# A change to a kernel

A Trainium2 kernel in raw Bass. Each change is traced through the code before it is run; then its result is given, and at the end why.

## The inputs

From the reference program:

~~~python
D_MODEL = 1024
BATCH = 1
SEQ = 256
DEPTH = 1
MIX = D_MODEL // 2
GM_CHUNK = 128
GM_GROUPS = 4
GM_GW = MIX // GM_GROUPS
CONV_WIDTH = 4
LRU_BLOCKS = 8
LRU_BW = MIX // LRU_BLOCKS
LRU_C = 8.0
N_HEADS = 8
HEAD_DIM = MIX // N_HEADS
N_KV = 2
HPG = N_HEADS // N_KV
CMP_LEN = 32
CMP_STRIDE = 16
SLC_LEN = 64
SLC_TOPN = 8
WIN = 512
Q_BLOCK = 128
NSA_Q = N_HEADS * HEAD_DIM
NSA_KV = N_KV * HEAD_DIM
POOL_WINDOWS = (2, 4, 8, 16)
POOL_GROUPS = len(POOL_WINDOWS)
POOL_GW = MIX // POOL_GROUPS
N_BRANCH = 4
N_GROUPS = 4
EXPERTS_PER_GROUP = 4
N_EXPERTS = N_GROUPS * EXPERTS_PER_GROUP
EXPERT_TOPK = 2
D_EXPERT = D_MODEL // 2
EPS = 1e-6
NEG_INF = -1e30
FORCE_SCORE = 1e6
IN_SPLITS = (MIX, MIX, MIX, MIX, NSA_Q, 6 * NSA_KV, 3 * N_HEADS, MIX, N_BRANCH * D_MODEL)
N_IN = sum(IN_SPLITS)
_gather_bg = jax.vmap(jax.vmap(_gather_blocks))
DEPTH_2 = 2
CHUNK = 64
HEAD_DIM_2 = 64
NORM_EPS = 1e-6
D_RWKV = D_MODEL // 2
N_RWKV_HEADS = D_RWKV // HEAD_DIM_2
D_CONV = D_MODEL // 2
def setup_inputs(seed=0):
    out = dict(first_inputs(seed))
    for name, value in second_inputs(seed + 1).items():
        if name != "x":
            out[name + "_2"] = value
    return out
def setup_inputs(seed=0):
    import zlib
    import numpy as np
    out = dict(_drawn_inputs(seed))
    spreads = {}
    factors = {'gm_norm_g': 8.0,
     'gm_b': 2.703,
     'lru_ba': 8.0,
     'lru_bx': 8.0,
     'cmp_pe': 8.0,
     'pool_scale': 2.914,
     'router_b_expert': 4.842,
     'a_lnx_g_2': 4.844,
     'a_lnx_b_2': 3.607,
     'b_ln_g_2': 3.477,
     'b_ln_b_2': 3.665,
     'c_q_norm_g_2': 7.591,
     'c_k_norm_g_2': 8.0,
     'router_b_group': 8.0}
    for name, (base, spread) in spreads.items():
        noise = np.random.default_rng([zlib.crc32(name.encode()), seed]).standard_normal(out[name].shape)
        drawn = base * np.exp(spread * noise) if base else spread * noise
        out[name] = jnp.asarray(drawn.astype(out[name].dtype))
    for name, factor in factors.items():
        out[name] = (out[name] * factor).astype(out[name].dtype)
    return out
~~~

## The kernel

This version passes the check below. Parts that the changes do not touch are left out, as marked.

~~~python
import numpy as np
import concourse.bass as bass
from concourse import mybir
from contextlib import ExitStack
FP32 = mybir.dt.float32
BF16 = mybir.dt.bfloat16
F32R = mybir.dt.float32r
ACT = mybir.ActivationFunctionType
ALU = mybir.AluOpType
AX = mybir.AxisListType
P = 128
D = 1024
T = 256
KD = D // P
# ... lines 15 to 17 left out
UNIT = 2048
UC = UNIT // KD
SPLIT = 3
RING = 5
# ... lines 22 to 26 left out
N_CMP = 15
# ... lines 28 to 38 left out
ARENA = 26368
SIDES_2 = ["gu", "kk", "kn", "bo"] + ["f"] + [f"hs{n}" for n in range(8)]
SCALE = HD ** -0.5
N_GRP = 4
GRP_STEPS = N_EXP // N_GRP * D_EXP // UC
MOE_STEPS = N_GRP * GRP_STEPS
N_TILES = N_GRP + 1
# ... lines 46 to 51 stand in the diff
        table[name] = (at, width)
        at += width
# ... lines 54 to 72 left out
def constants():
# ... lines 74 to 91 left out
    first = (i[:, None] // 2 == i[None, :] // 2) & (i[:, None] < i[None, :])
# ... lines 93 to 106 left out
BRANCH = 8
SQUARE = 4
BR_ORDER = (0, 3, 2, 1)
FILL = [unit for n in BR_ORDER[:2] for unit in [("mg", 4 * n + j) for j in range(4)] + [("br", 2 * n), ("br", 2 * n + 1)]] + \
    [("mg", 4 * n + j) for n in (1, 2) for j in range(4)] + [("br", 2 * n + half) for n in BR_ORDER[2:] for half in range(2)]
ITEMS = [unit + (part,) for unit in FILL for part in range(2)]
# ... lines 113 to 115 left out
MG_ITEMS = [i for i, (kind, n, part) in enumerate(ITEMS) if kind == "mg" or n // 2 in SPLIT_BR]
# ... lines 117 to 128 left out
def gated_units(gate, up, down):
    g = gate.reshape(2, 4, P, -1, UC)
    u = up.reshape(2, 4, P, -1, UC)
    both = np.stack([g, u], 4).transpose(3, 0, 2, 1, 4, 5).reshape(-1, 2, P, UNIT)
# ... lines 133 to 137 left out
def step_units(gate, up, down):
    g = gate.reshape(2, 4, P, -1, UC)
    u = up.reshape(2, 4, P, -1, UC)
    both = np.stack([g, u], 4).transpose(3, 0, 2, 1, 4, 5).reshape(-1, 2, P, UNIT)
# ... lines 142 to 144 left out
def pack(parts, given):
    out = np.zeros((P, sum(w for _, w in parts)), np.float32)
    table, _ = offsets(parts)
# ... lines 148 to 158 left out
def lay_out(a):
    a = {k: np.asarray(v) for k, v in a.items()}
    w_in = a["w_in"][0]
    first = np.concatenate([w_in[:, :3328], w_in[:, 3352:]], 1)
# ... lines 163 to 216 left out
def build(nc, x, gains, stream, small_1, cmp_w1, small_2, consts, slots, out):
    extra = 3 * (SPARSE_STEPS - MOE_STEPS)
    n_units = stream.shape[0] + extra
    with ExitStack() as ctx:
# ... lines 221 to 223 left out
        def S(name):
            if name not in sems:
                sems[name] = ctx.enter_context(nc.semaphore("s_" + name))
            return sems[name]
        with nc.sbuf_tensor("ring_lo", [P, RING, UNIT], F32R) as ring_lo:
            pass
        ring = sb("ring", [P, RING, UNIT])
        con = sb("con", [P, W_C])
        with nc.sbuf_tensor("late_1", [P, DEAD_1], F32R) as late_1:
            pass
        sm1 = sb("sm1", [P, W_1])
        sm2 = sb("sm2", [P, W_2])
        X = sb("X", [P, TT, D])
        with nc.sbuf_tensor("cmp_area", [P, 2 * 32 * HD], FP32) as cmp_area:
# ... lines 238 to 249 stand in the diff
        tiny = sb("tiny", [P, 256])
        overflow = sb("overflow", [P, 1], mybir.dt.int32)
        with nc.sbuf_tensor("arena", [P, ARENA], FP32) as arena:
            pass
        with nc.sbuf_tensor("arena_r", [P, ARENA], F32R) as arena_r:
            pass
        w_a = sb("w_a", [P, SPLIT, 2, UNIT], F32R)
        with nc.sbuf_tensor("xg", [P, 2, 2, KD, P], F32R) as xg:
            pass
        with nc.sbuf_tensor("h_route", [P, KD, T], FP32) as h_route:
# ... lines 260 to 262 left out
        with nc.sbuf_tensor("hid_m", [P, 2, 2, 2, P], F32R) as hid_m, nc.sbuf_tensor("place_m", [P, N_GRP, T], F32R) as place_m:
            pass
        hid_2 = sb("hid_2", [P, 2, 2, 2, T], F32R)
        with nc.sbuf_tensor("y_2", [P, 2, D], F32R) as y_2:
            pass
        F = sb("F", [P, TT, D])
        with nc.sbuf_tensor("junk", [P, TT, 2 * D], BF16) as junk:
            pass
        with nc.sbuf_tensor("ST", [P, TT, N_SLOT], F32R) as ST, nc.sbuf_tensor("sil_m", [P, UC], FP32) as sil_m, \
                nc.sbuf_tensor("mid_m", [P, 2, UC], FP32) as mid_m:
            pass
        sil = sb("sil", [P, TT, UC])
        hid = sb("hid", [P, 2, TT, UC])
        spare = sb("spare", [P, D // 2])
        h_hi, h_lo = h_2[:, 0, :, :], h_2[:, 1, :, :]
        bank = [ctx.enter_context(nc.psum_tensor(f"bank{n}", [P, 512], FP32)) for n in range(8)]
# ... lines 279 to 288 left out
        def tiles(ap, n):
            return ap.rearrange("p (m t) -> p m t", m=n)
# ... lines 291 to 344 left out
        g_max, k_max, rank, slot, g_ofs, m1, m2, w1, w2, g_sum = (cut(2) for _ in range(10))
        g_exp, key, one_g, in_g, o1, o2, rest, tmp_8 = (tiles(cut(8), 2) for _ in range(8))
        before = cut(4)
# ... lines 348 to 405 left out
        ss_p, ss_n, rp, rn, ss_t = small(200, 4), small(204, 2), small(206, 2), small(208, 2), small(210, 2)
# ... lines 407 to 412 left out
        FULL, unit = {}, 0
# ... lines 414 to 431 left out
        D_UNITS = {"proj": 0, "w_out": PROJ_1 + BRANCH, "moe": PROJ_1 + BRANCH + SQUARE}
# ... lines 433 to 441 left out
        STEPS = {"moe": SPARSE_STEPS, "ffn0": FFN_STEPS, "ffn1": FFN_STEPS, "ffn2": FFN_STEPS, "ffn3": FFN_STEPS}
        GU0, SPLIT0, SLOT, PREV = {}, {}, {}, {}
# ... lines 444 to 469 left out
        LO = {}
# ... lines 471 to 475 left out
        RELEASE = dict(LO)
# ... lines 477 to 483 left out
        for unit in (FULL["vs"][1] - 1, FULL["vw"][1] - 1):
# ... lines 485 to 488 left out
        def w_slot(unit):
            s = SLOT[unit]
            return w_a[:, s, :, :] if s < SPLIT else w_b[:, s - SPLIT, :, :]
        def place_A(name, s):
            return 3 * s - 1 if s else 0
# ... lines 494 to 522 left out
        def ab_at(part):
            return len(MG_ITEMS) + len(OUT_HI) + len(AB_SPLIT) + AB_PARTS.index(part) + 1
        ab_hi, ab_lo = (tiles(arena_r[:, n * KD * T:(n + 1) * KD * T], KD) for n in range(2))
        def ab_split(n):
            i, unit = AB_SPLIT.index(n), FULL[f"ab{n}"][1] - 1
            at = (2 * KD * T, phase, phase + 5 * MT * T)[i]
            return unit, arena_r[:, at:at + UNIT], len(MG_ITEMS) + len(OUT_HI) + i + 1
# ... lines 530 to 535 stand in the diff
                return name, n
            return (FOLLOW[name], n - 3 * STEPS[name]) if name in FOLLOW else None
        TURN0, HI0, H32, n_turn, n_hi, n_32 = {}, {}, {}, 0, 0, 0
        for name in ("proj", "moe", "ffn0", "ab", "ffn1", "ffn2", "c", "ffn3"):
# ... lines 540 to 545 left out
        SUMS = {"moe": ("w_out", "add"), "ffn0": ("moe", "first"), "ab": ("ffn0", "half"), "ffn1": ("ab_out", "whole"),
                "ffn2": ("ffn1", "half"), "c": ("ffn2", "half"), "ffn3": ("c_out", "whole"), "end": ("ffn3", "half")}
        SIDE_BEFORE = {"moe": "wx1"}
        def turn_bank(name, t, half):
            return 4 + 2 * t + half if name == "moe" else 2 * t + half
        FIRST_SPLIT = {"moe": "moe", "ffn1": "ffn1", "ffn3": "ffn3"}
# ... lines 552 to 558 stand in the diff
            return half_sums(name, t) is not None or (SUMS[name][1] == "whole" and t == 1)
        def scaled_rows(name, t, half):
# ... lines 561 to 563 left out
        GAIN_POST = {name: len(NORMS) - 1 + n for n, name in enumerate(["ffn0"] + POSTS)}
        def sums_ready(name, t):
            of = SUMS[name][0]
            if name == "ffn0":
                return "scattered", last_scattered(t, 1)
# ... lines 569 to 574 stand in the diff
            wide = UNIT // k // 2
            src, low = (r[:, unit % RING, :].rearrange("p (k n) -> p k n", k=k)[:, :, part * wide:(part + 1) * wide] for r in (ring, ring_lo))
# ... lines 577 to 598 left out
        for steps in (("one_g", "rt_1", "rank_read", "rt_2", "w_6", "over_ok", "rc_ok"), ("gain_row", "lg_0", "lg_1", "ranked", "rc_full", "placed"),
                      ("rt_e", "rt_e", "place_ok"), ("lam_abs", "lam_u", "log_a", "e_ok"), ("w_half", "lam_z", "lam_l"),
                      ("f_abs", "f_one", "f_ratio"), ("f_exp", "f_log"), ("ln_conv", "ln_centered", "ln_scaled"), ("ln_mean", "ln_sq", "ln_root"),
                      ("biases", "shift_6", "gate_in", "shift_3")):
# ... lines 603 to 606 left out
        def _(sp):
            group = []
            def unit_at(u):
# ... lines 610 to 615 left out
                if not group:
                    sp.wait_ge(S("route_dve"), AT["over_ok"])
# ... lines 618 to 620 left out
            def load(u):
                if u >= RING:
                    name, count = RELEASE.get(u - RING, ("unit_used", u - RING + 1))
                    sp.wait_ge(S(name), count)
                sp.dma_start(ring[:, u % RING, :], unit_at(u)).then_inc(S(f"unit{u % RING}"), 16)
            def load_gain(row, place):
                sp.dma_start(G[:, place, :], gains[row:row + 1, :].to_broadcast([P, D])).then_inc(S(f"gain{place}"), 16)
            sp.dma_start(X[:, 0, :], x[0:P, :]).then_inc(S("x"), 16)
            sp.dma_start(X[:, 1, :], x[P:T, :]).then_inc(S("x2"), 16)
            for u in range(2):
                load(u)
            sp.dma_start(sm1[:, :], small_1[:, :]).then_inc(S("sm1"), 16)
            load(2)
            sp.dma_start(con[:, P:W_C], consts[:, P:W_C]).then_inc(S("con"), 16)
# ... lines 635 to 641 stand in the diff
                if u == D_UNITS["w_out"] + SQUARE - 1:
                    sp.wait_ge(S("y_b"), 1)
                    load_gain(NB["moe"], 1)
                if u in gain_at:
# ... lines 646 to 651 stand in the diff
                    if name != "moe":
                        sp.wait_ge(S("x_new"), 4 * (NB[name] - 1))
                        load_gain(GAIN_POST[name], 0)
                load(u)
                if u == D_UNITS["moe"]:
                    sp.dma_start(slot_no, slots[:, :]).then_inc(S("slot_no"), 16)
            for t in range(TT):
                for half in range(2):
                    d = slice(512 * half, 512 * half + 512)
                    sp.wait_ge(S("x_new"), new_rows("end", t, half))
                    sp.dma_start(out[t * P:(t + 1) * P, d], X[:, t, d]).then_inc(S("stored"), 16)
            sp.wait_ge(S("stored"), 64)
        @block.gpsimd
        def _(pool):
# ... lines 666 to 677 left out
            def post_power(name):
                kind = SUMS[name][1]
                for t in range(TT):
                    if kind in ("half", "whole"):
                        pool.wait_ge(S("ss_p"), 4 * POSTS.index(name) + 2 * t + 2)
# ... lines 683 to 691 left out
            def pre_power(name, t):
                pool.wait_ge(S("ss_n"), 2 * NB[name] + t + 1)
                if name in ("moe", "ab", "c"):
                    two_sums(rn[:, t:t + 1], ss_h, t, EPS).then_inc(S("rn"), 1)
                elif name == "ffn0":
                    link(power(rn[:, t:t + 1], ss_n[:, t:t + 1], EPS))
                    pool.tensor_tensor(rn[:, t:t + 1], rn[:, t:t + 1], rp[:, t:t + 1], ALU.mult).then_inc(S("rn"), 1)
                else:
                    power(rn[:, t:t + 1], ss_n[:, t:t + 1], EPS).then_inc(S("rn"), 1)
# ... lines 701 to 716 left out
            src, dst = win_a, win_b
            for m, w in enumerate(WINDOWS):
# ... lines 719 to 721 left out
                first = C("pool_n").rearrange("p (m t) -> p m t", m=4)[:, m, :]
# ... lines 723 to 727 left out
                src, dst = dst, src
# ... lines 729 to 740 left out
        def _(act):
# ... lines 742 to 746 left out
            def evac(name, dst, func, scale=1.0, wide=None):
# ... lines 748 to 755 left out
                else:
                    src = tiles(bank[5 + n % 2][:, 0:dst.shape[1] * wide], dst.shape[1])[:, :, 0:dst.shape[2]]
                act.activation(dst, src, func, scale=scale).then_inc(S("proj_free"), 1)
            def root_mean(name, scale=1.0 / D, eps=0, width=T):
                act.wait_ge(S("side_full"), SI[name] + 1)
                act.activation(rstd[:, 0:width], bank[7][:, 0:width], ACT.Sqrt, bias=C("eps")[:, eps:eps + 1], scale=scale)\
                   .then_inc(S("side_free"), 1)
# ... lines 763 to 768 stand in the diff
            def split_ahead(name, n, units):
                if n + 2 < units:
                    split(name, n + 2)
            def post_square(name, t, half):
                kind, at = SUMS[name][1], 4 * POSTS.index(name)
                if half == 0 and half_sums(name, t):
                    act.wait_ge(S("half_sums"), half_sums(name, t))
                elif half == 0 and by_half(name, t):
                    act.wait_ge(S("unit_used"), D_UNITS[SUMS[name][0]] + (3 if name == "ffn1" else 2))
# ... lines 778 to 781 left out
                act.activation(junk[:, t, 512 * half:512 * half + 512], sums[2 * t + half][:, :], ACT.Square,
                               scale=1.0 / 16 if kind == "half" else 1.0 / 32,
# ... lines 784 to 787 left out
            def post_moe():
                def route_half(t, half):
                    act.wait_ge(S("x_turned"), 4 * NB["moe"] + 2 * t + half + 1)
                    act.activation(h_route[:, 4 * half:4 * half + 4, t * P:(t + 1) * P], tiles(bank[turn_bank("moe", t, half)][:, :], 4),
                                   ACT.Copy).then_inc(S(("x_route", "x_route_2")[half]), 1)
# ... lines 793 to 799 left out
                high_half(0, 1).then_inc(S("f_hi"), 1)
# ... lines 801 to 806 left out
                high_half(1, 1).then_inc(S("f_hi"), 1)
# ... lines 808 to 836 left out
            def ab_high(n):
                unit, high, _ = ab_split(n)
# ... lines 839 to 905 left out
            def gate_split(m):
                unit, src, dst, _ = gate_half(m)
# ... lines 908 to 953 left out
            def exp(n):
# ... lines 955 to 958 left out
                for t in range(TT):
                    if slot_of(n)[1] == 0:
                        dst, src = p_cmp[:, b, t * P:t * P + N_CMP], att_s[:, b, t * 16:t * 16 + N_CMP]
                    else:
                        a, z = (0, P) if t == 0 else (P, 3 * P)
                        dst, src = att_p[n % 3][:, a:z], att_s[:, b, a:z]
# ... lines 965 to 972 left out
            def run_item(i):
                kind, n, part = ITEMS[i]
                if i in SIDE_AT:
                    name = SIDE_AT[i]
                    act.wait_ge(S("side_full"), SI[name] + 1)
                    for t in range(2):
# ... lines 979 to 981 left out
                        else:
                            dst, bias = (th_r, hb_a) if name[:2] == "wa" else (th_i, hb_x)
# ... lines 984 to 1021 left out
            def merged_high(part):
                n = int(part[1])
                if part[0] == "u":
                    unit, high = merged_unit(n)
                    act.wait_ge(S(f"unit{unit % RING}"), 16 * (unit // RING + 1))
                    act.activation(high, ring[:, unit % RING, :], ACT.Copy).then_inc(S("gate_hi"), 1)
# ... lines 1028 to 1034 left out
            def sparse():
                m0, places = D_UNITS["moe"], 3 * SPARSE_STEPS
                def split_at(n):
                    split(*(("moe", n) if n < places else ("ffn0", n - places)))
# ... lines 1039 to 1044 left out
                def y_high(i):
                    for half in range(2):
# ... lines 1047 to 1050 left out
                        act.activation(y_2[:, 0, 512 * half:512 * half + 512], bank[6 + half][:, :], ACT.Copy).then_inc(S("y_hi"), 1)
# ... lines 1052 to 1062 left out
                for s in range(SPARSE_STEPS):
                    i, j = s // GRP_STEPS, s % GRP_STEPS
                    if s == 0:
                        act.wait_ge(S("route_dve"), AT["rc_ok"])
                    act.wait_ge(S("unit_used"), m0 + place_A("moe", s) + 2)
# ... lines 1068 to 1075 stand in the diff
                        act.activation(place_m[:, 2:4, :], tiles(bank[1][:, :], 2), ACT.Copy)
                        act.activation(place_of(N_GRP), bank[2][:, 0:T], ACT.Copy).then_inc(S("route_act"), 1)
# ... lines 1078 to 1087 left out
            def gated(name):
                last = STEPS[name] - 1
                def split_at(n):
                    at = in_order(name, n)
                    if at is not None:
                        split(*at)
                def silu(s, t):
# ... lines 1095 to 1104 stand in the diff
                    act.activation(hid_2[:, s % 2, :, 0, tok], tiles(bank[6][:, :], 2)[:, :, tok], ACT.Copy).then_inc(S("hid_hi"), 1)
                silu(0, 0)
                split(name, 3)
                split_at(4)
# ... lines 1109 to 1116 stand in the diff
                    split_at(3 * s + 5)
                silu(last, 0)
                hid_in(last - 1, range(0, 2))
                split_at(3 * last + 3)
                silu(last, 1)
                hid_in(last, range(0, 1))
# ... lines 1123 to 1130 left out
            def shifted_in(n):
                act.wait_ge(S(FULL[f"ab{n}"][0]), FULL[f"ab{n}"][1])
                for m in range(2 * n, 2 * n + 2):
                    act.activation(pp[:, m, :], bank[5 + GI[f"ab{n}"] % 2][:, (m % 2) * T:(m % 2 + 1) * T], ACT.Copy,
                                   scale=one_mu[:, m:m + 1])
# ... lines 1136 to 1143 left out
            act.activation(pp[:, 13, :], pp[:, 13, :], ACT.Tanh, scale=0.5).then_inc(S("lora_in"), 1)
            shifted_in(2)
            act.wait_ge(S("lora_full"), 1)
            for m in range(MT):
                act.activation(lw[:, m, :], bank[m // 2][:, (m % 2) * T:(m % 2 + 1) * T], ACT.Tanh,
                               bias=hd_base[:, m:m + 1], scale=0.5).then_inc(S("lora_out"), 1)
            for m in range(MT):
                act.activation(rate[:, m, :], bank[2 + m // 2][:, (m % 2) * T:(m % 2 + 1) * T], ACT.Tanh,
                               bias=hi_base[:, m:m + 1], scale=0.5).then_inc(S("lora_out"), 1)
# ... lines 1153 to 1155 left out
            act.activation(e_n[:, :, :], cum_l[:, :, :], ACT.Exp, scale=-1.0).then_inc(S("exps"), 1)
# ... lines 1157 to 1213 left out
            def roots(c):
                act.wait_ge(S("gn_var"), c + 1)
                act.activation(gn_rs[:, 8 * c:8 * c + 8], gn_sum[:, 8 * c:8 * c + 8], ACT.Sqrt, bias=C("eps")[:, 1:2],
                               scale=1.0 / HD).then_inc(S("gn_root"), 1)
# ... lines 1218 to 1239 left out
            for m in range(MT):
                act.activation(H[:, MT + m, :], cacc[:, m, :], ACT.Silu, bias=P2("ln_b")[:, m:m + 1],
                               scale=P2("ln_g")[:, m:m + 1]).then_inc(S("y_conv"), 1)
# ... lines 1243 to 1339 left out
        def _(dve):
# ... lines 1341 to 1400 left out
                    dve.tensor_tensor(h_lo[:, ks, tok], src, h_hi[:, ks, tok].bitcast(FP32), ALU.subtract).then_inc(S("h_lo"), 1)
# ... lines 1402 to 1607 left out
                    dve.tensor_tensor(y_lo[place], (u, yd)[place], y_hi[place].bitcast(FP32), ALU.subtract).then_inc(S("f_lo"), 1)
# ... lines 1609 to 1632 left out
                dve.tensor_copy(h_route[:, 4:8, 0:P], tiles(bank[turn_bank("moe", 0, 1)][:, :], 4)).then_inc(S("x_route_2"), 1)
# ... lines 1634 to 1637 left out
                dve.tensor_tensor(f_lo[:, t, :], F[:, t, :], f_hi[:, t, :].bitcast(FP32), ALU.subtract).then_inc(S("f_lo"), 1)
# ... lines 1639 to 1712 left out
                dve.tensor_tensor(ab_lo[:, :, tok], H[:, :, tok], ab_hi[:, :, tok].bitcast(FP32), ALU.subtract).then_inc(S("h_lo"), 1)
# ... lines 1714 to 1741 left out
            def sparse():
                m0, places = D_UNITS["moe"], 3 * SPARSE_STEPS
                def split_at(n):
                    split(*(("moe", n) if n < places else ("ffn0", n - places)))
# ... lines 1746 to 1770 left out
                dve.tensor_tensor(g_exp, gl, bc(g_max, 4), ALU.subtract).then_inc(S("route_dve"), 1)
# ... lines 1772 to 1799 left out
                dve.tensor_tensor(w2, m2, m1, ALU.subtract).then_inc(S("route_dve"), 1)
# ... lines 1801 to 1813 left out
                dve.tensor_copy(w_6[:, :, 4:6], bc(rn, 2)).then_inc(S("route_dve"), 1)
# ... lines 1815 to 1821 left out
                split_at(2)
# ... lines 1823 to 1825 left out
                for s in range(SPARSE_STEPS):
                    i, j = s // GRP_STEPS, s % GRP_STEPS
# ... lines 1828 to 1837 stand in the diff
                        split_at(3 * s + 3)
                    if j == 0 and i:
# ... lines 1840 to 1849 left out
                    if s == SPARSE_STEPS - 3:
                        both_gains()
                y_low(N_TILES - 1)
            def gated(name):
                last = STEPS[name] - 1
                def split_at(n):
# ... lines 1856 to 1864 stand in the diff
                    dve.wait_ge(S("hid_hi"), n)
# ... lines 1866 to 1883 stand in the diff
                hid_made(last, 1)
                hid_left(last, range(0, 1))
                split_at(3 * last + 4)
                if name == "ffn2":
                    split("c", 0)
                hid_left(last, range(1, 2))
# ... lines 1890 to 2187 left out
                dve.tensor_tensor(fo_lo[:, p, :], f_o[:, p, :], fo_hi[:, p, :].bitcast(FP32), ALU.subtract).then_inc(S("f_lo"), 1)
# ... lines 2189 to 2217 left out
        def _(pe):
# ... lines 2219 to 2242 left out
            def lo_ready(unit):
                pe.wait_ge(S(LO[unit][0]), LO[unit][1])
# ... lines 2245 to 2446 left out
            def turn(n):
                pe.wait_ge(S("p_ok"), n + 1)
                if n >= 2:
                    pe.wait_ge(S("pt_free"), n - 1)
                ps = bank[2 + n % 2]
                src = p_cmp[:, n % 2, :] if slot_of(n)[1] == 0 else att_p[n % 3]
                for b in range(2 if slot_of(n)[1] == 0 else 3):
                    ins = pe.transpose(ps[:, b * P:(b + 1) * P], src[:, b * P:(b + 1) * P], C("ident"))
                ins.then_inc(S("pt_full"), 1)
            def values(n):
                pair, kind = n // 6, slot_of(n)[1]
# ... lines 2458 to 2531 left out
            def sparse():
# ... lines 2533 to 2541 left out
                def gather(i, n):
                    at = 2 * P * (i // 2) if i < N_GRP else N_SLOT - 2 * P
                    for k in range(2):
                        d = slice((2 * n + k) * P, (2 * n + k + 1) * P)
                        for t in range(TT):
                            if i == 0 and n == 0 and k == 0:
                                pe.wait_ge(S("slots_ok"), t + 1)
                                pe.wait_ge(S("f_lo"), len(SPLIT_BR) + t + 1)
# ... lines 2550 to 2575 left out
                def down(s, fs=range(2)):
# ... lines 2577 to 2583 left out
                    for n, (f, half) in enumerate(places):
# ... lines 2585 to 2589 left out
                        if s == SPARSE_STEPS - 1 and n == 1:
                            ins.then_inc(S("gathered"), 1)
# ... lines 2592 to 2603 stand in the diff
                        pe.wait_ge(S("route_act"), AT["place_ok"])
                    if i:
                        pe.wait_ge(S("x_part"), 4 * i)
                        pe.wait_ge(S("gat_lo"), tile_ready(i + 1))
                    for t in range(TT):
                        for half in range(2):
                            for a in range(2):
                                ins = pe.matmul(sums[2 * t + half][:, :], place_of(i)[:, t * P:(t + 1) * P],
                                                y_2[:, a, 512 * half:512 * half + 512], start=(a == 0), stop=(a == 1))
# ... lines 2613 to 2615 left out
                    gather(0, n)
                pe.wait_ge(S("gat_lo"), 2)
# ... lines 2618 to 2624 stand in the diff
                    if s == 0:
                        pe.wait_ge(S("gat_lo"), 4)
# ... lines 2627 to 2667 left out
            def gated(name, then):
                u0, g0, last = D_UNITS[name], GU0[name], STEPS[name] - 1
                turns = [TURN0[name]]
                def first_gate_up(t):
                    w = [parts(u0 + j, 4) for j in range(2)]
                    for j in range(2):
                        if t == 0:
                            lo_ready(u0 + j)
                        pe.wait_ge(S("h_hi"), HI0[name] + 2 * t + j + 1)
# ... lines 2677 to 2680 left out
                    for j in range(2):
                        if t == 0 and j == 1:
                            x_turn(name, 1, (0,))
                        pe.wait_ge(S("h_lo"), HI0[name] + 2 * t + j + 1)
# ... lines 2685 to 2689 left out
                    if t == 0:
                        ins.then_inc(S("gu_0"), 1)
                        x_turn(name, 1, (1,))
                def gate_up(s, t):
                    pe.wait_ge(S("hid_ok"), 2 * (g0 + s - 1) + t + 1)
                    a = place_A(name, s)
                    for j in range(2):
# ... lines 2697 to 2699 left out
                        for k in range(4):
                            x_hi, x_lo = (x[:, 4 * j + k, t * P:(t + 1) * P] for x in (h_hi, h_lo))
                            first, end = j == 0 and k == 0, j == 1 and k == 3
# ... lines 2703 to 2707 left out
                    if t == 0:
                        ins.then_inc(S("gu_0"), 1)
                def turn(s, ts):
                    pe.wait_ge(S("hid_ok"), 2 * (g0 + s) + ts.stop)
                    if turns[0]:
                        pe.wait_ge(S("hid_done"), turns[0])
                    turns[0] += 1
                    for t in ts:
                        for f in range(2):
                            ins = pe.transpose(bank[6][:, f * T + t * P:f * T + (t + 1) * P], hid[:, s % 2, t, f * P:(f + 1) * P],
                                               C("ident"))
                    ins.then_inc(S("hid_turned"), 1)
# ... lines 2720 to 2726 left out
                def down_ready(s, ts):
                    pe.wait_ge(S("hid_done"), TURN0[name] + s + ts.start + 1)
                    lo_ready(u0 + place_D(name, s))
                def down_tile(s, t):
                    for f in range(2):
                        for half in range(2):
                            ins = down(s, t, f, half)
                    return ins
                def down_last(t, between=False):
                    for half in range(2):
# ... lines 2737 to 2740 left out
                        if half == 0:
                            ins.then_inc(S("half_sums"), 1)
# ... lines 2743 to 2751 stand in the diff
                    if s < last:
                        down_ready(s - 1, range(0, 2))
                        down_tile(s - 1, 0)
                        down_tile(s - 1, 1).then_inc(S("unit_used"), 1)
                down_ready(last - 1, range(0, 2))
# ... lines 2757 to 2761 left out
                down_tile(last - 1, 1).then_inc(S("unit_used"), 1)
                down_ready(last, range(1, 2))
                down_last(1, then == "ffn2").then_inc(S("unit_used"), 1)
# ... lines 2765 to 2768 left out
            def ab_unit(n):
# ... lines 2770 to 2775 left out
                pe.wait_ge(S("h_lo"), HI0["ab"] + 2)
# ... lines 2777 to 2795 left out
                ab_unit_tile(n, 1, n == AB_ORDER[0]).then_inc(S("unit_used"), 1)
# ... lines 2797 to 3210 left out
~~~

## The check

Each version is built for the chip and then run in the instruction-level simulator with its race detector on. The run must end, and the outputs must be finite and agree with the reference within bounds. A version can fail by a data race, a semaphore race, a deadlock, NaN or inf, wrong values, a read of memory that it has not written, or a refusal by the build. The simulator fills memory that was never written with NaN and refuses most reads of bytes that still belong to an earlier tile.

## Change 1, to the kernel above

~~~diff
--- before.py
+++ after.py
@@ -46,6 +46,7 @@
 SPARSE_STEPS = N_TILES * GRP_STEPS
 N_SLOT = N_TILES * P
 FFN_STEPS = D_FF // UC
+PAIRS = (3, 7)
 def offsets(parts):
     at, table = 0, {}
     for name, width in parts:
@@ -238,12 +239,16 @@
             pass
         with nc.sbuf_tensor("xg_third", [P, 2, KD, P], F32R) as xg_third:
             pass
+        with nc.sbuf_tensor("sum_hi", [P, UNIT], F32R) as sum_hi:
+            pass
         G = sb("G", [P, 2, D])
         gain_row, ones_row = G[0:1, 0, :], G[0:1, 1, 0:P]
         with nc.sbuf_tensor("f_hi", [P, TT, D], F32R) as f_hi:
             pass
         H = sb("H", [P, KD, T])
         with nc.sbuf_tensor("f_lo", [P, TT, D], F32R) as f_lo:
+            pass
+        with nc.sbuf_tensor("xs_hi", [P, 4, 4, P], F32R) as xs_hi:
             pass
         SQ = sb("SQ", [P, KD, T])
         rstd = sb("rstd", [P, T])
@@ -530,6 +535,21 @@
         def conv_rows(part):
             n = int(part[1])
             return slice(MT + 2 * n, MT + 2 * n + 2)
+        x_raw, x_sum = tiles(sm1[:, 0:KD * T], KD), H[:, :, :].rearrange("p k t -> p (k t)").rearrange("p (i k t) -> p i k t", i=4, k=4)
+        xs_lo = f_lo[:, :, :].rearrange("p t n -> p (t n)").rearrange("p (i k t) -> p i k t", i=4, k=4)
+        w_sum, w_sum_lo = F[:, :, :].rearrange("p t n -> p (t n)"), y_2[:, :, :].rearrange("p a n -> p (a n)")
+        m_1, c_12, c_22, c_21 = (sm1[:, 512 * n:512 * n + 512] for n in range(4))
+        FFNS = ["ffn0", "ffn1", "ffn2", "ffn3"]
+        PAIR_DVE = ["t1", "t3", "t2", "t4", "t2_lo", "u2", "t4_lo", "u3", "c21", "t1_lo", "w", "c12", "c22"]
+        FFN_DVE = ["x_raw", "s1", "s2", "s3", "s4"] + [f"{step}_0" for step in PAIR_DVE[:3]] + ["s_lo"] + [f"{step}_0" for step in PAIR_DVE[3:]] \
+            + [f"{step}_{i}" for i in range(1, len(PAIRS)) for step in PAIR_DVE]
+        FFN_ACT = ["s_hi"] + [f"{step}_{i}" for i in range(len(PAIRS)) for step in ("t2_hi", "m1", "t4_hi", "t1_hi")]
+        FFN_PE = [f"{step}_{i}" for i in range(len(PAIRS)) for step in ("m6", "m7", "m4", "m5")]
+        def ffn_at(steps, name, step):
+            return SPARSE_STEPS + FFNS.index(name) * len(steps) + steps.index(step) + 1
+        def pair_units(name, s):
+            a = D_UNITS[name] + place_A(name, s)
+            return a, a + 1, a + 3, a + 4
         FOLLOW = {"moe": "ffn0", "ffn1": "ffn2"}
         def in_order(name, n):
             if n < 3 * STEPS[name]:
@@ -552,7 +572,6 @@
         POSTS = [name for name in NORMS if name in SUMS and SUMS[name][1] in ("half", "whole")]
         SCALED = ("proj", "ab", "c")
         PRE_LAST = ("ffn2",)
-        FFNS = ["ffn0", "ffn1", "ffn2", "ffn3"]
         def half_sums(name, t):
             return 2 * FFNS.index(SUMS[name][0]) + t + 1 if SUMS[name][0] in FFNS else None
         def by_half(name, t):
@@ -569,6 +588,14 @@
             if t == 0:
                 return "sums_0", NB[name] - (NB[name] > NB["ffn0"])
             return "unit_used", D_UNITS[of] + (3 * STEPS[of] if of in STEPS else SQUARE)
+        for name in FFNS:
+            for i, s in enumerate(PAIRS):
+                b11, b21, _, _ = pair_units(name, s)
+                RELEASE[b11] = ("ffn_pe", ffn_at(FFN_PE, name, f"m6_{i}"))
+                RELEASE[b21] = ("ffn_pe", ffn_at(FFN_PE, name, f"m4_{i}"))
+        def tops_done(name, s):
+            paired = 2 * len(PAIRS) * FFNS.index(name) + 2 * sum(n + 1 < s for n in PAIRS)
+            return GU0[name] + s + 1 - paired
         def gate_half(m):
             kind, n, part = ITEMS[MG_ITEMS[m]]
             unit, k = (FULL[f"mg{n}"][1] - 1, KD) if kind == "mg" else (FULL[f"br{n}b"][1] - 1, MT)
@@ -635,7 +662,7 @@
             for u in range(3, RING):
                 load(u)
             sp.dma_start(sm2[:, :], small_2).then_inc(S("sm2"), 16)
-            gain_at = {D_UNITS[of] + (102 if of == "moe" else 7): name for name, of in (
+            gain_at = {D_UNITS[of] + (102 if of == "moe" else 3 * FFN_STEPS - 2 if of in FFNS else 7): name for name, of in (
                 ("ffn0", "moe"), ("ab", "ffn0"), ("ffn1", "ab"), ("ffn2", "ffn1"), ("c", "ffn2"),
                 ("ffn3", "c"), ("end", "ffn3"))}
             for u in range(RING, n_units):
@@ -646,6 +673,8 @@
                     name = gain_at[u]
                     if name == "ffn0":
                         sp.wait_ge(S("unit_used"), D_UNITS["moe"] + place_A("moe", 4 * GRP_STEPS - 1) + 2)
+                    if name in SUMS and SUMS[name][0] in FFNS:
+                        sp.wait_ge(S("ffn_pe"), ffn_at(FFN_PE, SUMS[name][0], FFN_PE[-1]))
                     if name != "end":
                         sp.wait_ge(S("hs"), 4 * NB[name])
                         load_gain(NB[name], 1)
@@ -763,6 +792,8 @@
             def split(name, n):
                 unit = D_UNITS[name] + n
                 act.wait_ge(S(f"unit{unit % RING}"), 16 * (unit // RING + 1))
+                if name in FFNS and (n - 2) % 3 == 0 and (n - 2) // 3 in PAIRS:
+                    act.wait_ge(S("ffn_dve"), ffn_at(FFN_DVE, name, f"t2_{PAIRS.index((n - 2) // 3)}"))
                 if PREV[unit] is not None:
                     act.wait_ge(S("unit_used"), PREV[unit] + 1)
                 act.activation(w_slot(unit)[:, 0, :], ring[:, unit % RING, :], ACT.Copy).then_inc(S("w_hi"), 1)
@@ -1068,8 +1099,8 @@
                     act.activation(sil_m[:, :], bank[4][:, 0:UC], ACT.Silu, scale=rc[:, 6 * i + 4:6 * i + 5]).then_inc(S("m_silu"), 1)
                     if s:
                         split_at(3 * s + 3)
-                    act.wait_ge(S("m_turned"), s + 1)
-                    act.activation(hid_m[:, s % 2, :, 0, :], tiles(bank[5][:, 0:T], 2), ACT.Copy).then_inc(S("m_hi"), 1)
+                    act.wait_ge(S("ffn_pe"), s + 1)
+                    act.activation(hid_m[:, s % 2, :, 0, :], tiles(bank[5][:, 0:T], 2), ACT.Copy).then_inc(S("ffn_act"), 1)
                     if s == 2:
                         act.wait_ge(S("pe_step"), AT["placed"])
                         act.activation(place_m[:, 0:2, :], tiles(bank[0][:, :], 2), ACT.Copy)
@@ -1095,10 +1126,44 @@
                     if s == 0:
                         act.wait_ge(S("rn"), 2 * NB[name] + t + 1)
                     if t == 0:
-                        act.wait_ge(S("gu_0"), GU0[name] + s + 1)
+                        act.wait_ge(S("gu_0"), tops_done(name, s))
                     else:
                         act.wait_ge(S("unit_used"), D_UNITS[name] + place_A(name, s) + 2)
-                    act.activation(sil[:, t, :], bank[4 + t][:, 0:UC], ACT.Silu, scale=rn[:, t:t + 1]).then_inc(S("silu"), 1)
+                    silu_of(bank[4 + t], t)
+                def silu_of(src, t):
+                    act.activation(sil[:, t, :], src[:, 0:UC], ACT.Silu, scale=rn[:, t:t + 1]).then_inc(S("silu"), 1)
+                def pair_ahead(i, s):
+                    if i == 0:
+                        act.wait_ge(S("ffn_dve"), ffn_at(FFN_DVE, name, "s4"))
+                        act.activation(xs_hi[:, :, :, :], x_sum, ACT.Copy).then_inc(S("ffn_act"), 1)
+                    else:
+                        act.wait_ge(S("ffn_pe"), ffn_at(FFN_PE, name, f"m5_{i - 1}"))
+                    act.wait_ge(S("ffn_dve"), ffn_at(FFN_DVE, name, f"t2_{i}"))
+                    act.activation(sum_hi[:, :], ring[:, pair_units(name, s)[0] % RING, :], ACT.Copy).then_inc(S("ffn_act"), 1)
+                def pair(i, s):
+                    b11, b21, _, _ = pair_units(name, s)
+                    act.wait_ge(S("unit_used"), b11 + 1)
+                    act.activation(m_1, bank[4][:, :], ACT.Copy).then_inc(S("ffn_act"), 1)
+                    hid_in(s - 1, range(0, 2))
+                    split_at(3 * s + 3)
+                    act.wait_ge(S("ffn_dve"), ffn_at(FFN_DVE, name, f"t4_{i}"))
+                    act.wait_ge(S("ffn_pe"), ffn_at(FFN_PE, name, f"m6_{i}"))
+                    act.activation(sum_hi[:, :], ring[:, b21 % RING, :], ACT.Copy).then_inc(S("ffn_act"), 1)
+                    act.wait_ge(S("unit_used"), b21 + 1)
+                    silu_of(bank[4], 0)
+                    split_at(3 * s + 4)
+                    act.wait_ge(S("ffn_pe"), ffn_at(FFN_PE, name, f"m4_{i}"))
+                    act.activation(sum_hi[:, :], w_sum, ACT.Copy).then_inc(S("ffn_act"), 1)
+                    act.wait_ge(S("ffn_dve"), ffn_at(FFN_DVE, name, f"c21_{i}"))
+                    silu_of(c_21, 1)
+                    split_at(3 * s + 5)
+                    hid_in(s, range(0, 2))
+                    split_at(3 * s + 6)
+                    for t, c in enumerate((c_12, c_22)):
+                        act.wait_ge(S("ffn_dve"), ffn_at(FFN_DVE, name, f"c{t + 1}2_{i}"))
+                        silu_of(c, t)
+                    split_at(3 * s + 7)
+                    split_at(3 * s + 8)
                 def hid_in(s, ts):
                     act.wait_ge(S("hid_turned"), TURN0[name] + s + ts.start + 1)
                     tok = slice(P * ts.start, P * ts.stop)
@@ -1109,8 +1174,14 @@
                 silu(0, 1)
                 split_at(5)
                 for s in range(1, last):
+                    if s in PAIRS:
+                        pair(PAIRS.index(s), s)
+                    if s in PAIRS or s - 1 in PAIRS:
+                        continue
                     silu(s, 0)
                     hid_in(s - 1, range(0, 2))
+                    if s + 1 in PAIRS:
+                        pair_ahead(PAIRS.index(s + 1), s + 1)
                     split_at(3 * s + 3)
                     silu(s, 1)
                     split_at(3 * s + 4)
@@ -1828,10 +1899,10 @@
                     dve.wait_ge(S("m_silu"), s + 1)
                     e = 6 * i + j // 2
                     dve.scalar_tensor_tensor(mid_m[:, s % 2, :], bank[4][:, UC:2 * UC], rc[:, e:e + 1], sil_m[:, :], ALU.mult, ALU.mult)\
-                       .then_inc(S("m_ok"), 1)
+                       .then_inc(S("ffn_dve"), 1)
                     if s < SPARSE_STEPS - 1:
                         split_at(3 * s + 3)
-                    dve.wait_ge(S("m_hi"), s + 1)
+                    dve.wait_ge(S("ffn_act"), s + 1)
                     dve.tensor_tensor(hid_m[:, s % 2, :, 1, :], tiles(bank[5][:, 0:T], 2), hid_m[:, s % 2, :, 0, :].bitcast(FP32),
                                       ALU.subtract).then_inc(S("m_lo"), 1)
                     if s == SPARSE_STEPS - 1:
@@ -1856,9 +1927,9 @@
                     at = in_order(name, n)
                     if at is not None:
                         split(*at)
-                def hid_made(s, t):
+                def hid_made(s, t, src=None):
                     dve.wait_ge(S("silu"), 2 * (GU0[name] + s) + t + 1)
-                    dve.scalar_tensor_tensor(hid[:, s % 2, t, :], bank[4 + t][:, UC:2 * UC], rn[:, t:t + 1], sil[:, t, :], ALU.mult, ALU.mult)\
+                    dve.scalar_tensor_tensor(hid[:, s % 2, t, :], (bank[4 + t] if src is None else src)[:, UC:2 * UC], rn[:, t:t + 1], sil[:, t, :], ALU.mult, ALU.mult)\
                        .then_inc(S("hid_ok"), 1)
                 def hid_left(s, ts):
                     n = TURN0[name] + s + ts.start + 1
@@ -1866,18 +1937,101 @@
                     tok = slice(P * ts.start, P * ts.stop)
                     dve.tensor_tensor(hid_2[:, s % 2, :, 1, tok], tiles(bank[6][:, :], 2)[:, :, tok],
                                       hid_2[:, s % 2, :, 0, tok].bitcast(FP32), ALU.subtract).then_inc(S("hid_done"), 1)
+                def own(step):
+                    dve.wait_ge(S("ffn_dve"), ffn_at(FFN_DVE, name, step))
+                def x_sums():
+                    dve.tensor_tensor(x_raw, h_hi[:, :, :].bitcast(FP32), h_lo[:, :, :].bitcast(FP32), ALU.add).then_inc(S("ffn_dve"), 1)
+                    own("x_raw")
+                    a11, a12, a21 = x_raw[:, 0:4, 0:P], x_raw[:, 4:8, 0:P], x_raw[:, 0:4, P:T]
+                    a22 = x_raw[:, 4:8, P:T]
+                    dve.tensor_tensor(x_sum[:, 0], a21, a22, ALU.add).then_inc(S("ffn_dve"), 1)
+                    own("s1")
+                    dve.tensor_tensor(x_sum[:, 1], x_sum[:, 0], a11, ALU.subtract).then_inc(S("ffn_dve"), 1)
+                    dve.tensor_tensor(x_sum[:, 2], a11, a21, ALU.subtract).then_inc(S("ffn_dve"), 1)
+                    own("s2")
+                    dve.tensor_tensor(x_sum[:, 3], a12, x_sum[:, 1], ALU.subtract).then_inc(S("ffn_dve"), 1)
+                def weight_sums(i, s):
+                    b11, b21, b12, b22 = pair_units(name, s)
+                    raw = [ring[:, b % RING, :] for b in (b11, b21, b12, b22)]
+                    if i:
+                        dve.wait_ge(S("ffn_pe"), ffn_at(FFN_PE, name, f"m5_{i - 1}"))
+                    dve.wait_ge(S(f"unit{b12 % RING}"), 16 * (b12 // RING + 1))
+                    dve.tensor_tensor(w_sum, raw[2], raw[0], ALU.subtract).then_inc(S("ffn_dve"), 1)
+                    dve.wait_ge(S(f"unit{b22 % RING}"), 16 * (b22 // RING + 1))
+                    dve.tensor_tensor(raw[2], raw[3], raw[2], ALU.subtract).then_inc(S("ffn_dve"), 1)
+                    own(f"t3_{i}")
+                    dve.tensor_tensor(raw[0], raw[2], raw[0], ALU.add).then_inc(S("ffn_dve"), 1)
+                def last_weight_sum(i, s):
+                    b11, b21, _, _ = pair_units(name, s)
+                    own(f"t2_{i}")
+                    dve.tensor_tensor(ring[:, b21 % RING, :], ring[:, b21 % RING, :], ring[:, b11 % RING, :], ALU.subtract)\
+                       .then_inc(S("ffn_dve"), 1)
+                def sum_left(step, dst, src):
+                    dve.wait_ge(S("ffn_act"), ffn_at(FFN_ACT, name, step))
+                    dve.tensor_tensor(dst, src, sum_hi[:, :].bitcast(FP32), ALU.subtract).then_inc(S("ffn_dve"), 1)
+                def ring_left(step, unit):
+                    sum_left(step, ring_lo[:, unit % RING, :], ring[:, unit % RING, :])
+                def x_left():
+                    dve.wait_ge(S("ffn_act"), ffn_at(FFN_ACT, name, "s_hi"))
+                    dve.tensor_tensor(xs_lo, x_sum, xs_hi[:, :, :, :].bitcast(FP32), ALU.subtract).then_inc(S("ffn_dve"), 1)
+                def joined(dst, ps, more):
+                    dve.tensor_tensor(dst, ps[:, :], more, ALU.add).then_inc(S("ffn_dve"), 1)
+                def pair(i, s):
+                    b11, b21, _, b22 = pair_units(name, s)
+                    hid_left(s - 1, range(0, 2))
+                    dve.wait_ge(S("ffn_act"), ffn_at(FFN_ACT, name, f"m1_{i}"))
+                    dve.wait_ge(S("ffn_pe"), ffn_at(FFN_PE, name, f"m6_{i}"))
+                    joined(c_12, bank[7], m_1)
+                    split_at(3 * s + 3)
+                    hid_made(s, 0)
+                    ring_left(f"t4_hi_{i}", b21)
+                    dve.wait_ge(S("ffn_pe"), ffn_at(FFN_PE, name, f"m7_{i}"))
+                    joined(c_22, bank[7], m_1)
+                    split_at(3 * s + 4)
+                    dve.wait_ge(S("ffn_pe"), ffn_at(FFN_PE, name, f"m4_{i}"))
+                    joined(c_21, bank[7], m_1)
+                    sum_left(f"t1_hi_{i}", w_sum_lo, w_sum)
+                    hid_made(s, 1, c_21)
+                    dve.wait_ge(S("unit_used"), b22 + 1)
+                    own(f"u2_{i}")
+                    joined(c_12, bank[4], c_12)
+                    hid_left(s, range(0, 2))
+                    split_at(3 * s + 5)
+                    dve.wait_ge(S("ffn_pe"), ffn_at(FFN_PE, name, f"m5_{i}"))
+                    own(f"w_{i}")
+                    joined(c_12, bank[5], c_12)
+                    joined(c_22, bank[5], c_22)
+                    hid_made(s + 1, 0, c_12)
+                    split_at(3 * s + 6)
+                    hid_made(s + 1, 1, c_22)
+                    split_at(3 * s + 7)
+                    split_at(3 * s + 8)
                 hid_made(0, 0)
                 split(name, 3)
                 split_at(4)
                 hid_made(0, 1)
                 split_at(5)
                 for s in range(1, last):
+                    if s in PAIRS:
+                        pair(PAIRS.index(s), s)
+                    if s in PAIRS or s - 1 in PAIRS:
+                        continue
                     hid_made(s, 0)
                     hid_left(s - 1, range(0, 2))
+                    if s + 1 == PAIRS[0]:
+                        x_left()
                     split_at(3 * s + 3)
+                    if s + 1 in PAIRS:
+                        last_weight_sum(PAIRS.index(s + 1), s + 1)
                     hid_made(s, 1)
+                    if s + 1 in PAIRS:
+                        ring_left(f"t2_hi_{PAIRS.index(s + 1)}", pair_units(name, s + 1)[0])
                     split_at(3 * s + 4)
                     split_at(3 * s + 5)
+                    if s + 2 in PAIRS:
+                        if s + 2 == PAIRS[0]:
+                            x_sums()
+                        weight_sums(PAIRS.index(s + 2), s + 2)
                 hid_made(last, 0)
                 hid_left(last - 1, range(0, 2))
                 split_at(3 * last + 3)
@@ -2592,12 +2746,12 @@
                     if fs.stop == 2:
                         ins.then_inc(S("unit_used"), 1)
                 def turn(s):
-                    pe.wait_ge(S("m_ok"), s + 1)
+                    pe.wait_ge(S("ffn_dve"), s + 1)
                     if s:
                         pe.wait_ge(S("m_lo"), s)
                     for f in range(2):
                         ins = pe.transpose(bank[5][:, f * P:(f + 1) * P], mid_m[:, s % 2, f * P:(f + 1) * P], C("ident"))
-                    ins.then_inc(S("m_turned"), 1)
+                    ins.then_inc(S("ffn_pe"), 1)
                 def scatter(i):
                     pe.wait_ge(S("y_lo"), 2 * i + 2)
                     if i == 0:
@@ -2618,7 +2772,7 @@
                 for s in range(SPARSE_STEPS):
                     i, j = s // GRP_STEPS, s % GRP_STEPS
                     if s:
-                        pe.wait_ge(S("m_ok"), s)
+                        pe.wait_ge(S("ffn_dve"), s)
                     if j == 0 and i:
                         pe.wait_ge(S("gat_lo"), tile_ready(i))
                     gate_up(s, 0)
@@ -2743,9 +2897,53 @@
                             if between:
                                 x_turn(then, 0, (0,))
                     return ins
+                def sum_ready(step):
+                    pe.wait_ge(S("ffn_dve"), ffn_at(FFN_DVE, name, step))
+                def product(b, x, w, first):
+                    w = [of.rearrange("p (k n) -> p k n", k=4) for of in w]
+                    for k in range(4):
+                        pe.matmul(bank[b][:, :], x[0][:, k, :], w[0][:, k, :], start=(first and k == 0), stop=False)
+                        pe.matmul(bank[b][:, :], x[0][:, k, :], w[1][:, k, :], start=False, stop=False)
+                        ins = pe.matmul(bank[b][:, :], x[1][:, k, :], w[0][:, k, :], start=False, stop=(k == 3))
+                    return ins
+                def pair(i, s):
+                    b11, b21, b12, b22 = pair_units(name, s)
+                    own = [[x[:, 4 * j:4 * j + 4, t * P:(t + 1) * P] for x in (h_hi, h_lo)] for t, j in ((0, 0), (0, 1), (1, 1))]
+                    both = [[x[:, n, :, :] for x in (xs_hi, xs_lo)] for n in range(4)]
+                    whole = [[w_slot(b)[:, a, :] for a in range(2)] for b in (b11, b21, b12, b22)]
+                    pe.wait_ge(S("hid_ok"), 2 * (g0 + s - 1) + 1)
+                    lo_ready(b11)
+                    product(4, own[0], whole[0], True).then_inc(S("unit_used"), 1)
+                    turn(s - 1, range(0, 2))
+                    sum_ready(f"t2_lo_{i}")
+                    product(7, both[1], (sum_hi[:, :], ring_lo[:, b11 % RING, :]), True).then_inc(S("ffn_pe"), 1)
+                    pe.wait_ge(S("ffn_act"), ffn_at(FFN_ACT, name, f"m1_{i}"))
+                    lo_ready(b21)
+                    product(4, own[1], whole[1], False).then_inc(S("unit_used"), 1)
+                    sum_ready(f"u2_{i}")
+                    lo_ready(b12)
+                    product(7, both[2], whole[2], False).then_inc(S("ffn_pe"), 1)
+                    down_ready(s - 1, range(0, 2))
+                    down_tile(s - 1, 0)
+                    sum_ready(f"u3_{i}")
+                    product(7, own[2], (sum_hi[:, :], ring_lo[:, b21 % RING, :]), False).then_inc(S("ffn_pe"), 1)
+                    down_tile(s - 1, 1).then_inc(S("unit_used"), 2)
+                    pe.wait_ge(S("hid_ok"), 2 * (g0 + s) + 1)
+                    lo_ready(b22)
+                    product(4, both[3], whole[3], True).then_inc(S("unit_used"), 1)
+                    turn(s, range(0, 2))
+                    sum_ready(f"t1_lo_{i}")
+                    product(5, both[0], (sum_hi[:, :], w_sum_lo), True).then_inc(S("ffn_pe"), 1)
+                    down_ready(s, range(0, 2))
+                    down_tile(s, 0)
+                    down_tile(s, 1).then_inc(S("unit_used"), 1)
                 first_gate_up(0)
                 first_gate_up(1)
                 for s in range(1, last + 1):
+                    if s in PAIRS:
+                        pair(PAIRS.index(s), s)
+                    if s in PAIRS or s - 1 in PAIRS:
+                        continue
                     gate_up(s, 0)
                     turn(s - 1, range(0, 2))
                     gate_up(s, 1)
~~~

### Trace

1. The diff, in order.
- `PAIRS = (3, 7)` is added.
- SBUF gains `sum_hi` and `xs_hi`, both opened and closed at once.
- Views are added: `x_raw`, `m_1`, `c_12`, `c_22`, `c_21` on `sm1`; `x_sum` on `H`; `xs_lo` on `f_lo`; `w_sum` on `F`; `w_sum_lo` on `y_2`. Step tables `FFN_DVE`, `FFN_ACT`, `FFN_PE` are added.
- `RELEASE` changes for b11 and b21; `tops_done` recounts `gu_0`.
- SP: `gain_at` moves to `3 * FFN_STEPS - 2` with an `ffn_pe` wait.
- ACT: a `t2` wait in `split`; `m_turned`/`m_hi` become `ffn_pe`/`ffn_act`; `silu_of`, `pair_ahead`, `pair` are new.
- DVE: `m_ok` becomes `ffn_dve`; `x_sums`, `weight_sums`, `last_weight_sum`, `sum_left`, `x_left`, `pair` are new.
- PE: renamed semaphores; `product` and `pair` use banks 4, 5, 7.

2. Algebra. `x_sum` holds S1=A21+A22, S2=S1-A11, S3=A11-A21, S4=A12-S2. The weights give T1=b12-b11 in `w_sum`, T3=b22-b12 in the slot of b12, T2=T3+b11 in the slot of b11, and b21-T2 (minus T4) in the slot of b21. Bank 7 accumulates S2·T2, then S3·T3, then A22·(-T4). With `m_1` added, the three readings are U2, U3 and C21. C12 is U2+M3+M5 and C22 is U3+M5. This is Winograd's form, with correct signs.

3. Do the count tables match program order? For pair 0, DVE issues x_raw, s1..s4, t1, t3, t2 at s=1. At s=2 it issues s_lo, t4, t2_lo. In `pair` come u2, t4_lo, u3, c21, t1_lo, w, c12, c22. `FFN_DVE` lists the same order. ACT issues s_hi, t2_hi, m1, t4_hi, t1_hi; PE issues m6, m7, m4, m5. Both agree. The MoE contributes one increment per sparse step, which is the base `SPARSE_STEPS`.

4. Ring. For s=3, `place_A` is 8, so b11, b21, b12, b22 are places 8, 9, 11, 12, with D of step 2 at 10. These five occupy all five slots. Is b11 overwritten before its ordinary split? DVE's `split_at(3 * s + 5)` at s=1 is place 8, before `weight_sums`. Place 9 is split at s=2 before `last_weight_sum`. Place 11 is split after t2, held on ACT by the new `ffn_dve` wait. Place 12 needs the slot of place 7, which was split at s=1. Place 13 waits for m6, and m6 needs only places already loaded. No cycle appears in these loads.

5. `unit_used` in `pair` at s=3: M1 makes the offset 9, M2 10, the down product adds 2 for places 10 and 11 (12), M3 13, down(3) 14. These match ACT's `b11 + 1` and `b21 + 1` and DVE's `b22 + 1`. The Trainium skill's overview says compute semaphores increment by 1, while `.then_inc(S("unit_used"), 2)` on a matmul adds 2. Whether the builder refuses an amount of 2 is not shown, so no refusal follows from it.

6. PSUM. Bank 4: M2 waits for ACT's m1 copy; M3 waits for `hid_ok` of (s,0), which follows both reads. Bank 7: m7 waits for u2, and m4 for u3. Bank 5: m5 follows `turn(s - 1, range(0, 2))`, which waits for the second `hid_ok`. The next `gate_up(s + 2, t)` waits for the reads behind c12 and c22. `start` is set once per group on a bank with no other open group, so the written bits hold.

7. `sum_hi`: t4_hi waits for m6, t1_hi for m4, and the next t2_hi for m5 of the previous pair. `ring_lo` over `ring` is an in-place residual, taken after ACT's high copy through `sum_left`'s wait. That one is safe because the high part lives in `sum_hi`, a separate place.

8. Do `xs_hi` and `xs_lo` likewise have separate places? The allocation reads: `H = sb("H", ...)`, then `with nc.sbuf_tensor("f_lo", [P, TT, D], F32R) as f_lo: pass`, then `with nc.sbuf_tensor("xs_hi", [P, 4, 4, P], F32R) as xs_hi: pass`, then `SQ = sb(...)`. A closed block gives its bytes back, so `f_lo` starts just after `H`, `xs_hi` starts at the same address, and `SQ` does as well. `f_lo` is 2·1024 = 2048 words and `xs_hi` is 4·4·128 = 2048 words: exactly the same 8192 bytes per partition. `f_hi`, by contrast, lies over `H`.

9. `xs_lo = f_lo[...]` rearranged with i=4, k=4 has the same linear order as `xs_hi`. Thus element (i,k,t) of both is one word. ACT writes `xs_hi` from `x_sum`. DVE then runs `dve.tensor_tensor(xs_lo, x_sum, xs_hi[...].bitcast(FP32), ALU.subtract)`, which replaces each high word by its residual.

10. Could any line restore or read the high part first? PE's earliest read of `both` is m6, after `sum_ready(f"t2_lo_{i}")`. Index t2_lo_0 comes after s_lo, so the overwrite is always complete. ACT copies `x_sum` only at i == 0, so pair 1 reads residuals too. In `product`, `x[0]` and `x[1]` are therefore both the residual.

11. Effect. M6, M7, M5 and M3 use a rounding remainder of S in place of S, so they nearly vanish. C11 is right. C12 becomes about M1, C21 about M1-M4, and C22 about M1. Three of four 128-token by hidden-step blocks are wrong at steps 3, 4, 7 and 8, in all four FFNs. All values stay finite, as the residuals were written.

12. Would the detector object instead? DVE's write waits for `s_hi`; every PE read waits for a later `ffn_dve` count. The accesses are ordered, and these bytes were written under the alias. No race or unwritten read arises here.

13. Remaining places. `tops_done("ffn0", 5)` subtracts 2 for pair 3,4, matching the two missing `gu_0` increments. `w_sum` on `F`, `sm1` and `y_2` have earlier users in omitted lines; nothing printed shows a conflict.

14. Weighing. The certain fault is that `xs_lo` lands on `xs_hi` on every schedule, making the block products wrong by their full size. The increment of 2 and the omitted users of `sm1` and `F` are only possible concerns. The forecast is a run that ends with finite but wrong outputs.

Verdict before the run: it gives wrong values (chance of passing: 4 in 100).

### Result

The version read memory that it had not written, or went out of bounds.

~~~text
RuntimeError: Attempt to read data for sbuf tensor xs_hi (id: 20) accessed memory that's potentially conflicting with
  - f_lo (line 249, 
~~~

## Trying a fix

Steps 8 and 9 found the overlap; step 12's dismissal of a refusal was wrong. Id 20 is `xs_hi`; line 249 belongs to `f_lo`, where the message is cut. `xs_lo` needs separate F32R bytes: `f_hi`, over `H`, fits, because `x_sum` ends with that subtraction.

~~~diff
--- before.py
+++ after.py
@@ -537,5 +537,5 @@
             return slice(MT + 2 * n, MT + 2 * n + 2)
         x_raw, x_sum = tiles(sm1[:, 0:KD * T], KD), H[:, :, :].rearrange("p k t -> p (k t)").rearrange("p (i k t) -> p i k t", i=4, k=4)
-        xs_lo = f_lo[:, :, :].rearrange("p t n -> p (t n)").rearrange("p (i k t) -> p i k t", i=4, k=4)
+        xs_lo = f_hi[:, :, :].rearrange("p t n -> p (t n)").rearrange("p (i k t) -> p i k t", i=4, k=4)
         w_sum, w_sum_lo = F[:, :, :].rearrange("p t n -> p (t n)"), y_2[:, :, :].rearrange("p a n -> p (a n)")
         m_1, c_12, c_22, c_21 = (sm1[:, 512 * n:512 * n + 512] for n in range(4))
~~~

`xs_hi` keeps its bytes over `SQ`, while the residual replaces `x_sum` word for word, after the `s_hi` wait, as `ring_lo` does over `ring`. No space is added. `H` now stays live until m5 of the second pair; DVE waits for that count before the next FFN's sums. A left-out writer of `H`, or a hidden fault on `sm1` or `F`, is the remaining risk, and it looks small. Chance of passing: 88 in 100.

The patched version stopped with an error in the simulator.

~~~text
RuntimeError: I-11584: start=False matmul into bank4 outside an open accumulation group in that PSUM bank (none started, already stopped, or the data belongs to another group): missing start=True?
~~~

### A second try, on top of the first

The first fault is gone: the run gets past the reads of `xs_hi`, and a hidden fault now shows. In the PE's `pair`, bank4 gets `product(4, own[0], whole[0], True)`, whose last matmul has `stop=(k == 3)`. The next product there, with `whole[1]`, passes `False`, so its first matmul is start=False on a stopped group. Bank 7 repeats this at m7 and m4. Each product stops so that ACT or DVE can read it, yet the next adds to it. A repair must open a group per product and add outside PSUM. `m_1` is free after u2, so DVE adds M2 there as c11; u3 adds to `c_12` and c21 to `c_22`. Delaying `stop` would be shorter, but would leave reads inside open groups.

~~~diff
--- before.py
+++ after.py
@@ -541,5 +541,5 @@
         m_1, c_12, c_22, c_21 = (sm1[:, 512 * n:512 * n + 512] for n in range(4))
         FFNS = ["ffn0", "ffn1", "ffn2", "ffn3"]
-        PAIR_DVE = ["t1", "t3", "t2", "t4", "t2_lo", "u2", "t4_lo", "u3", "c21", "t1_lo", "w", "c12", "c22"]
+        PAIR_DVE = ["t1", "t3", "t2", "t4", "t2_lo", "u2", "c11", "t4_lo", "u3", "c21", "t1_lo", "w", "c12", "c22"]
         FFN_DVE = ["x_raw", "s1", "s2", "s3", "s4"] + [f"{step}_0" for step in PAIR_DVE[:3]] + ["s_lo"] + [f"{step}_0" for step in PAIR_DVE[3:]] \
             + [f"{step}_{i}" for i in range(1, len(PAIRS)) for step in PAIR_DVE]
@@ -1150,6 +1150,6 @@
                     act.wait_ge(S("ffn_pe"), ffn_at(FFN_PE, name, f"m6_{i}"))
                     act.activation(sum_hi[:, :], ring[:, b21 % RING, :], ACT.Copy).then_inc(S("ffn_act"), 1)
-                    act.wait_ge(S("unit_used"), b21 + 1)
-                    silu_of(bank[4], 0)
+                    act.wait_ge(S("ffn_dve"), ffn_at(FFN_DVE, name, f"c11_{i}"))
+                    silu_of(m_1, 0)
                     split_at(3 * s + 4)
                     act.wait_ge(S("ffn_pe"), ffn_at(FFN_PE, name, f"m4_{i}"))
@@ -1983,12 +1983,16 @@
                     dve.wait_ge(S("ffn_pe"), ffn_at(FFN_PE, name, f"m6_{i}"))
                     joined(c_12, bank[7], m_1)
+                    dve.wait_ge(S("unit_used"), b21 + 1)
+                    own(f"u2_{i}")
+                    joined(m_1, bank[4], m_1)
                     split_at(3 * s + 3)
-                    hid_made(s, 0)
+                    hid_made(s, 0, m_1)
                     ring_left(f"t4_hi_{i}", b21)
                     dve.wait_ge(S("ffn_pe"), ffn_at(FFN_PE, name, f"m7_{i}"))
-                    joined(c_22, bank[7], m_1)
+                    joined(c_22, bank[7], c_12)
                     split_at(3 * s + 4)
                     dve.wait_ge(S("ffn_pe"), ffn_at(FFN_PE, name, f"m4_{i}"))
-                    joined(c_21, bank[7], m_1)
+                    own(f"u3_{i}")
+                    joined(c_21, bank[7], c_22)
                     sum_left(f"t1_hi_{i}", w_sum_lo, w_sum)
                     hid_made(s, 1, c_21)
@@ -2920,12 +2924,12 @@
                     pe.wait_ge(S("ffn_act"), ffn_at(FFN_ACT, name, f"m1_{i}"))
                     lo_ready(b21)
-                    product(4, own[1], whole[1], False).then_inc(S("unit_used"), 1)
+                    product(4, own[1], whole[1], True).then_inc(S("unit_used"), 1)
                     sum_ready(f"u2_{i}")
                     lo_ready(b12)
-                    product(7, both[2], whole[2], False).then_inc(S("ffn_pe"), 1)
+                    product(7, both[2], whole[2], True).then_inc(S("ffn_pe"), 1)
                     down_ready(s - 1, range(0, 2))
                     down_tile(s - 1, 0)
                     sum_ready(f"u3_{i}")
-                    product(7, own[2], (sum_hi[:, :], ring_lo[:, b21 % RING, :]), False).then_inc(S("ffn_pe"), 1)
+                    product(7, own[2], (sum_hi[:, :], ring_lo[:, b21 % RING, :]), True).then_inc(S("ffn_pe"), 1)
                     down_tile(s - 1, 1).then_inc(S("unit_used"), 2)
                     pe.wait_ge(S("hid_ok"), 2 * (g0 + s) + 1)
~~~

Every product now starts and stops its own group, and each overwrite waits for the copy or sum that reads the bank. `PAIR_DVE` lists c11 where DVE issues it, so all later counts move together. c11 waits for M2, which needs only weights split earlier, so no cycle appears. The risks are a miscounted wait around c11 or another fault still hidden after the second product, such as one resting on left-out lines. Chance of passing: 73 in 100.

The patched version passed the check.

The run confirms both patches together, and the first also by the changed error; on a chip it was not run. The overlap is cured. Bank 4 and bank 7 give up accumulation across products, and DVE gains one addition per pair. "`m_1` is free after u2" holds only with the patch, since u3 and c21 had read it. M2 "needs only weights split earlier" is false: it also waits for m1. The second run had not got past all "the reads of `xs_hi`": on PE only m6's comes before M2, and m7, M3 and m5 read it later. "A repair must open a group per product" is too strong: a later `stop` was not tried, and whether this simulator refuses a read inside an open group is not shown.

## Why change 1 failed

The check's own text decides the first case: the simulator refuses most reads of bytes that still belong to an earlier tile, and no exception is made for ordered, fully written bytes. DVE's `x_left` wrote `f_lo` over `xs_hi`, and the message names those two tensors. Before change 1 there was no `xs_hi`. A chip would be harmed: by the code, PE would multiply residuals in place of the sums' high parts (not run).

The second rule is the simulator's group check: with the `matmul` calls as written here, one with `start=False` must fall inside a group that is still open. The version before had no `product`. The chip differs here: the Trainium skill's page on PSUM says that the last-matmul flag has no observable effect and the written bits stay set, so M2 would have added to M1 (not run). The second patch therefore meets the simulator's rule; by that page a chip had no fault there.

The trace in hindsight. Steps 8 to 10 found the overlap, with correct sizes and order. Step 12 drew the wrong conclusion from it: "No race or unwritten read arises here." It noted that the bytes were "written under the alias" but did not hold that against the check's refusal of bytes that belong to an earlier tile. The refusal comes before any output is compared, so step 14's finite wrong outputs are never reached, and step 11's arithmetic describes a run without that check and the group check.

Step 6 judged the accumulation groups by the written bits alone: "`start` is set once per group". It did not ask whether `stop=(k == 3)` had closed the group before M2, m7 and m4 continued it. The second run stopped at bank4 for that.

Step 5's suspicion, `.then_inc(S("unit_used"), 2)`, stands in the patched version and was accepted.

To carry over. When a change adds a tensor in a closed `with` block, list every name over any of its bytes and, for each read, find the last write and the name it used. Most reads under another name are refused by this simulator before wrong values can show, even where the accesses are ordered. For each matmul with `start=False`, check as well that its own group in that bank has been started and not yet stopped.
